# A change to a kernel

A Trainium2 kernel in Tile. Each change is traced through the code before it is run; then its result is given, and at the end why.

## The inputs

From the reference program:

~~~python
D_MODEL = 1024
BATCH = 1
SEQ = 256
DEPTH = 4
GRID_W = 64
CTX_LEN = 256
N_MIXERS = 3
D_FF = 4 * D_MODEL
RMS_EPS = 1e-6
ROPE_BASE = 10000.0
Q_BLOCK = 128
FOURIER_GROUPS = 4
DIFF_HEADS = D_MODEL // 128
DIFF_HEAD_DIM = D_MODEL // (2 * DIFF_HEADS)
DIFF_V_DIM = 2 * DIFF_HEAD_DIM
MLA_HEADS = 16
MLA_NOPE_DIM = 64
MLA_ROPE_DIM = 32
MLA_V_DIM = 64
MLA_Q_RANK = 256
MLA_KV_RANK = 128
MLA_DOWN = MLA_Q_RANK + MLA_KV_RANK + MLA_ROPE_DIM
N_FOURIER = (DEPTH + 2) // 3
N_DIFF = (DEPTH + 1) // 3
N_MLA = DEPTH // 3
DEPTH_2 = 1
N_META = 16
MIX_WIDTH = D_MODEL
POOL_WIDTH = MIX_WIDTH // 2
POOL_WINDOWS = (2, 4, 8, 16)
N_POOL_GROUPS = 4
POOL_GROUP = POOL_WIDTH // N_POOL_GROUPS
GLA_HEADS = 4
GLA_VDIM = MIX_WIDTH - POOL_WIDTH
GLA_HEAD_V = GLA_VDIM // GLA_HEADS
GLA_KDIM = GLA_VDIM // 2
GLA_HEAD_K = GLA_KDIM // GLA_HEADS
GATE_RANK = 16
GATE_NORMALIZER = 16.0
CHUNK = 64
N_GROUPS = 4
EXPERTS_PER_GROUP = 4
N_EXPERTS = N_GROUPS * EXPERTS_PER_GROUP
EPS = 1e-6
def setup_inputs(seed=0):
    out = dict(first_inputs(seed))
    for name, value in second_inputs(seed + 1).items():
        if name != "x":
            out[name + "_2"] = value
    return out
def setup_inputs(seed=0):
    import zlib
    import numpy as np
    out = dict(_drawn_inputs(seed))
    spreads = {}
    factors = {'diff_lambda_q1': 7.6,
     'diff_subln_g': 3.131,
     'mla_q_norm_g': 8.0,
     'mla_kv_norm_g': 8.0,
     'b_router_group_2': 21.829,
     'b_router_expert_2': 4.819}
    for name, (base, spread) in spreads.items():
        noise = np.random.default_rng([zlib.crc32(name.encode()), seed]).standard_normal(out[name].shape)
        drawn = base * np.exp(spread * noise) if base else spread * noise
        out[name] = __import__('jax').numpy.asarray(drawn.astype(out[name].dtype))
    for name, factor in factors.items():
        out[name] = (out[name] * factor).astype(out[name].dtype)
    return out
~~~

## The kernel

This version passes the check below. Parts that the changes do not touch are left out, as marked.

~~~python
import math
from contextlib import ExitStack
from itertools import chain
import numpy as np
import concourse.bass as bass
import concourse.tile as tile
from concourse import mybir
from concourse.masks import make_identity
F32 = mybir.dt.float32
F32R = mybir.dt.float32r
I32 = mybir.dt.int32
AF = mybir.ActivationFunctionType
ALU = mybir.AluOpType
AX = mybir.AxisListType
PSUM = bass.MemoryType.PSUM
P = 128
D = 1024
NT = D // P
LAT = 256
TOK = 512
FF = 4096
EPS = 1e-6
UC = 1024
BANKS = {"a": 3, "b": 2, "w": 3}
HL_BUFS = 5
RAW_BUFS = 4
META = 16
MORE = 3
SEQ2 = META + LAT
KINDS = ("fourier", "diff", "mla", "fourier")
LAM_INIT = 0.8 - 0.6 * math.exp(-0.3 * 1)
CHUNK_ENDS = (15, 79, 143, 207, 271)
ALL = (0, 1, 2, 3, 4)
def _rows(w, kt):
    n = w.shape[1]
    return w.reshape(kt, P, n).transpose(1, 0, 2).reshape(P, kt * n)
def _cols(v):
    v = v.reshape(v.shape[:-1] + (v.shape[-1] // P, P))
    return np.moveaxis(v, -1, 0)
def _fourier_rows():
    idx = []
    for g in range(4):
        idx += [g * 256 + j for j in range(P)]
        idx += [g * 256 + (P if j == 0 else 256 - j) for j in range(P)]
    return idx
def _weight_units(stages):
    u = []
    def mt(name, layer, m, n=P, kt=8, c0=None):
        c0 = m * P if c0 is None else c0
        u.append((kt * n, lambda i: _rows(i[name][layer][:, c0:c0 + n], kt)))
    def mlp(l):
        def a(c):
            for m in range(4 * c, 4 * c + 4):
                mt("mlp_w1", l, m)
        def b(c):
            for q in range(4):
                u.append((UC, lambda i, q=q: _rows(
                    i["mlp_w2"][l][c * 512:(c + 1) * 512, q * 256:(q + 1) * 256], 4)))
        a(0)
        for c in range(8):
            if c + 1 < 8:
                a(c + 1)
            b(c)
# ... lines 64 to 89 left out
def _rope_pair(w):
    return np.concatenate([w, w[:, np.arange(32) ^ 8]], axis=1)
def _mla_q(w, q):
    w = w.reshape(256, 16, 96)
    out = []
    for h in range(4 * q, 4 * q + 4):
        parts = [w[:, h, :64], w[:, h, 64:], w[:, h, 64 + (np.arange(32) ^ 8)]]
        out += parts if h % 2 == 0 else parts[::-1]
    return np.concatenate(out, axis=1)
def _mla_kv(w, q):
    w = w.reshape(P, 16, 2, 64)[:, 4 * q:4 * q + 4]
    return np.concatenate([w[:, :, 0].reshape(P, 256), w[:, :, 1].reshape(P, 256)], axis=1)
# ... lines 102 to 117 left out
EXPERT_UNITS = 16 * 6
def _rope(rows, dim):
    n = dim // 4
    f = np.float32(10000.0) ** (-np.arange(n, dtype=np.float32) / np.float32(n))
    t = np.arange(rows * 64)
    ang = np.stack([(t // 64).astype(np.float32)[None] * f[:, None],
                    (t % 64).astype(np.float32)[None] * f[:, None]])
    cos, sin = np.cos(ang), np.sin(ang)
    c = np.stack([cos, cos], axis=1).reshape(dim, -1)
    s = np.stack([-sin, sin], axis=1).reshape(dim, -1)
    return c.astype(np.float32), s.astype(np.float32)
def _tables():
# ... lines 130 to 145 left out
    t["rope_diff"] = np.concatenate([np.tile(c, (2, 1)), np.tile(s, (2, 1))], axis=1)
# ... lines 147 to 153 left out
    t["iota"] = np.tile(np.arange(1, P + 1, dtype=np.float32)[None], (P, 1))
# ... lines 155 to 186 left out
    ws = np.zeros((len(units), P, UC), np.float32)
# ... lines 188 to 193 left out
class Weights:
    def __init__(s, b, widths):
        s.b, s.widths = b, list(widths)
        s.rows = [u * P for u in range(len(widths))]
        s.loaded = s.done = s.taken = s.freed = 0
        s.raw, s.hl = {}, {}
        s.part, s.step = 0, 512
        s.more, s.start = [], 0
    def widen(s, more):
        s.more, s.start = more, s.loaded
    def load(s):
        while s.loaded < len(s.widths) and s.loaded < s.done + RAW_BUFS + len(s.more):
            u = s.loaded
            k = (u - s.start) % (RAW_BUFS + len(s.more)) - RAW_BUFS
            if k < 0:
                s.raw[u] = s.b.fix.tile([P, UC], F32, name=f"raw{u}", tag="raw", bufs=RAW_BUFS)
            else:
                s.raw[u] = s.more[k]
            w = s.widths[u]
            step = 512 if s.more and u == s.start else w
            for c in range(0, w, step):
                s.b.nc.sync.dma_start(s.raw[u][:, c:c + step], s.b.a["ws"][bass.ds(s.rows[u], P), c:c + step])
            s.loaded += 1
    def piece(s):
# ... lines 218 to 220 left out
        if s.part == 0:
            s.hl[u] = tuple(s.b.fix.tile([P, UC], F32R, name=f"{n}{u}", tag=n, bufs=HL_BUFS)
# ... lines 223 to 235 left out
    def tick(s, n=3):
        for _ in range(n):
            if not s.piece():
                break
    def take(s):
        u = s.taken
        while s.done <= u:
            assert s.piece()
        s.taken += 1
        return s.hl[u]
    def free(s, n=1):
        for _ in range(n):
            del s.hl[s.freed]
            s.freed += 1
class Builder:
    def __init__(s, ctx, tc, a, out, stages, dump):
        s.ctx, s.tc, s.nc, s.a, s.out, s.dump = ctx, tc, tc.nc, a, out, dump
        nc = s.nc
        s.fix = ctx.enter_context(tc.tile_pool(name="fix", bufs=1))
        s.ps = ctx.enter_context(tc.tile_pool(name="ps", bufs=1, space=PSUM))
# ... lines 256 to 259 left out
        s.x = s.fix.tile([P, NT, TOK], F32, name="x")
# ... lines 261 to 266 left out
        s.ident = s.fix.tile([P, P], F32, name="ident")
        make_identity(nc, s.ident)
        s.ones = s.fix.tile([P, 32], F32, name="ones")
        nc.vector.memset(s.ones, 1.0)
        t = s.fix.tile([P, TOK], F32, name="thirty", tag="tmp", bufs=4)
        nc.vector.memset(t, 1.0 / 32)
        s.thirty_r = s.fix.tile([P, P], F32R, name="thirty_r")
        nc.vector.tensor_copy(s.thirty_r, t[:, :P])
        s.eps = s.fix.tile([P, 1], F32, name="eps")
        nc.vector.memset(s.eps, EPS)
        s.hhi = s.fix.tile([P, NT, TOK], F32R, name="hhi")
        s.hlo = s.fix.tile([P, NT, TOK], F32R, name="hlo")
        s.csilu = s.fix.tile([P, NT, 32], F32, name="csilu")
        nc.vector.memset(s.csilu, 0.0)
        nc.scalar.activation(s.csilu[:, :, 0:2], s.cond, AF.Silu)
        s.modt, s.amod = {}, {}
        s.acc = {}
    def const(s, name, shape, pool=None, dt=F32):
        t = (pool or s.fix).tile(shape, dt, name=f"c_{name}")
        v = t
        if len(shape) == 3:
            v = t.rearrange("p a b -> p (a b)")
        src = s.a[name]
        if len(src.shape) == 3:
            src = src.rearrange("p a b -> p (a b)")
        s.nc.sync.dma_start(v, src)
        return t
    def bank(s, name, tag):
        return s.ps.tile([P, TOK], F32, name=name, tag=tag, bufs=BANKS[tag])
    def split(s, src, hi, lo):
        s.nc.scalar.copy(hi, src)
        s.nc.vector.tensor_sub(lo, src, hi.bitcast(F32))
    def mm(s, out, terms, start=True, stop=True):
        n = len(terms)
        for i, (lh, ll, rh, rl) in enumerate(terms):
            f, l = start and i == 0, stop and i == n - 1
            s.nc.tensor.matmul(out, lh, rh, start=f, stop=False)
            s.nc.tensor.matmul(out, ll, rh, start=False, stop=False)
            s.nc.tensor.matmul(out, lh, rl, start=False, stop=l)
    def streams(s, n):
        return [(r, slice(r * LAT, (r + 1) * LAT)) for r in range(n // LAT)]
    def sq_acc(s, src, q=0):
        n = src.shape[-1]
        k, acc, last = s.acc.get(q, (0, None, None))
        tag, bufs = ("acc", 2) if k == 0 else ("sq", 3)
        new = s.fix.tile([P, SEQ2], F32, name="sq", tag=tag, bufs=bufs)[:, :n]
# ... lines 313 to 320 left out
    def row_rsqrt(s, accs, n, ch, name, tag="b"):
# ... lines 322 to 328 left out
        rs = s.fix.tile([P, 4], F32, name=f"rs_{name}", tag="rs", bufs=4)
# ... lines 330 to 338 left out
    def rsqrt(s, out, src, scale):
        nc, (p, w) = s.nc, src.shape
        v = s.fix.tile([P, 4], F32, name="rsv", tag="rsv", bufs=4)[:p, :w]
        q = s.fix.tile([P, 4], F32, name="rsq", tag="rsq", bufs=4)[:p, :w]
        nc.scalar.activation(q, src, AF.Sqrt, bias=s.eps[:p], scale=scale)
        nc.vector.tensor_scalar(v, src, scale, EPS, op0=ALU.mult, op1=ALU.add)
        nc.vector.reciprocal(q, q)
        nc.vector.tensor_mul(v, v, q)
        nc.vector.scalar_tensor_tensor(v, v, -0.5, q, op0=ALU.mult, op1=ALU.mult)
        nc.vector.scalar_tensor_tensor(out, v, 1.5, q, op0=ALU.add, op1=ALU.mult)
    def rstd(s, n, name, q=0):
        _, acc, last = s.acc.pop(q)
        return s.row_rsqrt([acc, last], n, D, name)
    def norm_h(s, q, a, b, name):
        nc = s.nc
        r = s.rstd(LAT, f"{name}{q}", q)
        c = slice(q * LAT, (q + 1) * LAT)
        for ct in range(NT):
            u = s.fix.tile([P, LAT], F32, name="u", tag="u", bufs=3)
            hi, lo = s.hhi[:, ct, c], s.hlo[:, ct, c]
            nc.vector.scalar_tensor_tensor(u, s.x[:, ct, c], a[:, ct, q:q + 1], r[:, :LAT], op0=ALU.mult, op1=ALU.mult)
            nc.scalar.activation(hi, u, AF.Identity, bias=b[:, ct, q:q + 1])
            nc.vector.scalar_tensor_tensor(lo, u, b[:, ct, q:q + 1], hi.bitcast(F32), op0=ALU.add, op1=ALU.subtract)
    def norm_mix(s, l):
        return lambda q: s.norm_h(q, s.amod[l][:, 0], s.modt[l][:, 0:8], f"mix{l}")
    def norm_mlp(s, l):
        return lambda q: s.norm_h(q, s.amod[l][:, 1], s.modt[l][:, 24:32], f"mlp{l}")
    def mod_steps(s, l, pool, parts=range(6), bufs=4):
        nc = s.nc
        raws, order = {}, [(c, kt) for c in parts for kt in range(NT)]
        def load(i):
            if i < len(order):
                c, kt = order[i]
                raws[i] = pool.tile([P, UC], F32, name=f"mw{l}_{c}{kt}", tag="mraw", bufs=bufs)
                s.mod_dma = nc.sync.dma_start(raws[i], s.a["mod_w"][l, kt * P:(kt + 1) * P, c * UC:(c + 1) * UC])
        if l not in s.modt:
            s.modt[l] = s.fix.tile([P, 48, 2], F32, name=f"modt{l}", tag="modt", bufs=2)
            s.amod[l] = s.fix.tile([P, 2, NT, 2], F32, name=f"amod{l}", tag="amod", bufs=2)
        modt, amod = s.modt[l], s.amod[l]
        for i in range(bufs):
            load(i)
        i = 0
        for c in parts:
            ps = s.bank(f"mod{l}_{c}", "a")
            for kt in range(NT):
                w = raws.pop(i)
                for j in range(4):
                    nc.tensor.matmul(ps[32 * j:32 * j + 32, :LAT], s.csilu[:, kt, :], w[:, j * LAT:(j + 1) * LAT],
                                     start=kt == 0, stop=kt == NT - 1, skip_group_check=True)
                load(i + bufs)
                i += 1
                if kt % 2:
                    yield
            sb = s.fix.tile([P, TOK], F32, name=f"modsb{l}_{c}", tag="tmp", bufs=4)
            nc.scalar.copy(sb[:, :LAT], ps[:, :LAT])
            yield
            tp = s.bank(f"modtp{l}_{c}", "b")
            for q in range(2):
                nc.tensor.transpose(tp[:, q * P:(q + 1) * P], sb[:, q * P:(q + 1) * P], s.ident)
            v = tp[:, :LAT].rearrange("p (q j x) -> p j q x", q=2, j=4)
            ct = slice(8 * c, 8 * c + 8)
            nc.vector.tensor_add(modt[:, ct].rearrange("p (j q) x -> p j q x", q=2), v[:, :, :, 0:2],
                                 s.mod_b[:, l, ct].rearrange("p (j q) -> p j q", q=2).unsqueeze(3).to_broadcast([P, 4, 2, 2]))
            if c in (1, 4):
                g = (s.g_mix, s.g_mlp)[c // 4]
                nc.vector.scalar_tensor_tensor(amod[:, c // 4], modt[:, ct], 1.0,
                                               g[:, l, :].unsqueeze(2).to_broadcast([P, NT, 2]), op0=ALU.add, op1=ALU.mult)
            yield
    def residual(s, ct, ps, gates, streams, stats=True):
        for q, c in streams:
            s.nc.vector.scalar_tensor_tensor(s.x[:, ct, c], ps[:, c], gates[:, ct, q:q + 1], s.x[:, ct, c],
                                             op0=ALU.mult, op1=ALU.add)
            if stats:
                s.sq_acc(s.x[:, ct, c], q)
                if stats == "last":
                    s.gain_last(ct)
    def gain_last(s, ct):
        v = s.x[:, ct, LAT:]
        s.nc.scalar.activation(v, s.x[:, ct, :LAT], AF.Copy, scale=s.g_last[:, 0, ct:ct + 1])
        s.sq_acc(v, 1)
    def gemm_k8(s, n, evac, mts=8, head=3, tail=0, src=None, after=None, late=False):
        hi, lo = src or (s.hhi, s.hlo)
        streams = s.streams(n)
        def part(ps, u, c, ks):
            s.mm(ps[:, c], [(u[0][:, k * P:(k + 1) * P], u[1][:, k * P:(k + 1) * P], hi[:, k, c], lo[:, k, c])
                            for k in ks], start=0 in ks, stop=NT - 1 in ks)
        if head:
            us = [s.w.take() for _ in range(head)]
            pss = [s.bank(f"gk{m}", "wwwaa"[m]) for m in range(head)]
            for c in [slice(0, n)] if late else [c for _, c in streams]:
                for k in range(NT):
                    for u, ps in zip(us, pss):
                        part(ps, u, c, [k])
            s.w.free(head)
            for m in range(head):
                evac(m, pss[m], streams)
                s.w.tick()
        if n == LAT:
            tail = 0
        for m in range(head, mts - tail):
            u, ps = s.w.take(), s.bank(f"gk{m}", "w")
            part(ps, u, slice(0, n), range(NT))
            s.w.free()
            evac(m, ps, streams)
            s.w.tick()
        if tail:
            us = [s.w.take() for _ in range(tail)]
            for q, c in streams:
                for z, u in enumerate(us):
                    m = mts - tail + z
                    ps = s.bank(f"gk{m}_{q}", "wa"[q])
                    part(ps, u, c, range(NT))
                    if q == len(streams) - 1:
                        s.w.free()
                    evac(m, ps, [(q, c)])
                    if q == len(streams) - 1:
                        s.w.tick()
                if after:
                    after(q)
        elif after:
            after(0)
    def mlp(s, l, n, filler, after):
        nc = s.nc
        gates = s.modt[l][:, 40:48]
        streams = s.streams(n)
        with s.tc.tile_pool(name=f"mlp{l}", bufs=1) as ph:
            fill = filler(ph)
            hid = {}
            def up(c):
                hid[c] = tuple(ph.tile([P, 4, n], F32R, name=f"hid{q}_{c}", tag=f"hid{q}", bufs=2)
                               for q in range(2))
                def evac(m, ps, _):
                    r = s.fix.tile([P, TOK], F32, name="relu", tag="tmp", bufs=4)
                    s.anchor = nc.scalar.activation(r[:, :n], ps[:, :n], AF.Relu).ins
                    q = s.fix.tile([P, TOK], F32, name="relu2", tag="tmp", bufs=4)
                    nc.scalar.activation(q[:, :n], r[:, :n], AF.Square)
                    s.split(q[:, :n], hid[c][0][:, m], hid[c][1][:, m])
                    if c or l == 0:
                        next(fill, None)
                s.gemm_k8(n, evac, mts=4, head=3 if c == 0 else 0)
            def part(ps, u, m, hl, c):
                s.mm(ps[:, c], [(u[0][:, k * 256 + m * P:][:, :P], u[1][:, k * 256 + m * P:][:, :P],
                                 hl[0][:, k, c], hl[1][:, k, c]) for k in range(4)])
            def down(c):
                hl = hid.pop(c)
                for z in range(4):
                    u = s.w.take()
                    for m in range(2):
                        ps = s.bank(f"dn{c}_{z}{m}", "a")
                        part(ps, u, m, hl, slice(0, n))
                        if m == 1:
                            s.w.free()
                        s.residual(2 * z + m, ps, gates, streams, stats=c == 7 and ("last" if l == 3 else True))
                        s.w.tick(2)
                    next(fill, None)
            def last_down(c):
                hl = hid.pop(c)
                us = [s.w.take() for _ in range(4)]
                for q, cols in streams:
                    for m in range(NT):
                        ps = s.bank(f"dn{c}_{m}{q}", "a")
                        part(ps, us[m // 2], m % 2, hl, cols)
                        if q == 1 and m % 2:
                            s.w.free()
# ... lines 503 to 523 left out
    def warm_sqrt(s):
        t = s.fix.tile([P, 1], F32, name="warm", tag="warm", bufs=2)
        s.nc.scalar.activation(t, s.eps, AF.Sqrt)
    def biased(s, gb, gates):
        def evac(ct, ps, streams):
            for q, c in streams:
                t = s.fix.tile([P, LAT], F32, name="y", tag="u", bufs=3)
                s.nc.scalar.activation(t, ps[:, c], AF.Identity, bias=gb[:, ct, q:q + 1], scale=gates[:, ct, q:q + 1])
                s.nc.vector.tensor_add(s.x[:, ct, c], s.x[:, ct, c], t)
                s.sq_acc(s.x[:, ct, c], q)
        return evac
    def fourier(s, l, n, fill):
        nc, j = s.nc, l // 3
        modt = s.modt[l]
        with s.tc.tile_pool(name=f"four{l}", bufs=1) as ph:
# ... lines 539 to 541 left out
            for name, w in (("dft_ch", 768), ("dft_seq", 1024)):
                raw = ph.tile([P, 1024], F32, name=f"raw_{name}", tag="rawtab", bufs=1)
                nc.sync.dma_start(raw[:, :w], s.a[name])
                hi = ph.tile([P, w], F32R, name=f"{name}_hi")
                lo = ph.tile([P, w], F32R, name=f"{name}_lo")
# ... lines 547 to 550 left out
            gb = ph.tile([P, NT, 2], F32, name="gb")
            fhi = ph.tile([P, NT, n], F32R, name="fhi")
            flo = ph.tile([P, NT, n], F32R, name="flo")
            nt = n // P
            ab = {}
            def stage1(g):
                hi = ph.tile([P, nt, 258], F32R, name=f"abh{g}", tag="abh", bufs=2)
                lo = ph.tile([P, nt, 258], F32R, name=f"abl{g}", tag="abl", bufs=2)
                ab[g] = (hi, lo)
                for t in range(nt):
                    ps = s.bank(f"s1_{g}{t}", "a")
                    c = slice(t * P, (t + 1) * P)
                    s.mm(ps[:, :258], [(s.hhi[:, 2 * g + k, c], s.hlo[:, 2 * g + k, c], chh[:, k], chl[:, k])
                                       for k in range(2)])
                    s.split(ps[:, :258], hi[:, t], lo[:, t])
                    next(fill, None)
            def stage2(g):
# ... lines 568 to 579 left out
                sp = ph.tile([P, n], F32, name="sp", tag="sp", bufs=1)
                sq = ph.tile([P, n], F32, name="sq2", tag="sq2", bufs=1)
                nc.scalar.copy(sp, pp[:, :n])
                nc.scalar.copy(sq, pq[:, :n])
                for k, (src, sc, other) in enumerate(((sq, 1, pp), (sp, 0, pq))):
                    f = s.fix.tile([P, TOK], F32, name="f", tag="tmp", bufs=4)
# ... lines 586 to 589 left out
            for g in range(4):
# ... lines 591 to 593 left out
                s.w.tick()
            for _ in fill:
                pass
            nc.vector.tensor_mul(gb, modt[:, 16:24, :], fb[:, j, :].unsqueeze(2).to_broadcast([P, NT, 2]))
            s.gemm_k8(n, s.biased(gb, modt[:, 16:24]), src=(fhi, flo), after=s.norm_mlp(l))
    def fourier_first(s):
        nc = s.nc
        H = P + 1
        with s.tc.tile_pool(name="first", bufs=1) as ph:
            xt = ph.tile([P, 4, D], F32, name="xt", tag="big")
            for q in range(4):
                nc.sync.dma_start(xt[:, q], s.a["x0"][:, q * D:(q + 1) * D])
            tabs = {}
            for name, w in (("dft_half", 516), ("dft_ch", 768)):
                raw = ph.tile([P, 768], F32, name=f"raw_{name}", tag="rawtab")[:, :w]
                nc.sync.dma_start(raw, s.a[name])
                tabs[name] = hl = [ph.tile([P, w], F32R, name=f"{name}{q}") for q in range(2)]
                s.split(raw, *hl)
            half, ch = ([v.rearrange("p (k c) -> p k c", k=2) for v in tabs[n]] for n in ("dft_half", "dft_ch"))
            m1 = s.const("m1", [P, 3], ph)
            fb = s.const("four_b", [P, 2, NT], ph)
            s.mod_b = s.const("mod_b", [P, 4, 48])
            s.g_mix = s.const("g_mix", [P, 4, NT])
            s.g_mlp = s.const("g_mlp", [P, 4, NT])
            s.g_last = s.const("g_last", [P, 2, NT])
            fill = s.mod_steps(0, ph, range(5))
            next(fill)
            xn = [v.rearrange("p a b -> p (a b)").rearrange("p (t c) -> p t c", t=4) for v in (s.hhi, s.hlo)]
            ss = ph.tile([P, 4], F32, name="ss")
            rs = ph.tile([P, 4], F32, name="rs0")
            for t in range(4):
                for z in range(2):
                    q = s.fix.tile([P, TOK], F32, name="sq", tag="tmp", bufs=4)
# ... lines 627 to 633 left out
                for u in (t - 1, t):
                    for z in range(2):
                        c = slice(z * TOK, (z + 1) * TOK)
                        q = s.fix.tile([P, TOK], F32, name="xn", tag="tmp", bufs=4)
# ... lines 638 to 644 left out
            W = 258
            F = ph.tile([P, NT, 2, W], F32, name="F", tag="big")
            for ct in range(NT):
                c = slice(ct * P, (ct + 1) * P)
                for r in range(2):
                    ps = s.bank(f"sd{ct}{r}", "w")
                    s.mm(ps[:, :W], [(xn[0][:, 2 * r + t, c], xn[1][:, 2 * r + t, c], half[0][:, t], half[1][:, t])
                                     for t in range(2)])
                    nc.scalar.copy(F[:, ct, r], ps[:, :W])
                next(fill)
            for _ in range(4):
                next(fill)
            modt = s.modt[0]
            Fm = [ph.tile([P, NT, 2, W], F32R, name=f"Fm{z}") for z in range(2)]
            b16 = ph.tile([P, NT, 2], F32, name="b16")
            nc.vector.tensor_scalar(b16, modt[:, 0:8], 16.0, None, op0=ALU.mult)
            c0 = ph.tile([P, NT, 2], F32, name="c0")
            nc.vector.tensor_mul(c0, F[:, :, :, 0], s.amod[0][:, 0])
            nc.vector.tensor_add(c0, c0, b16)
            s.split(c0, Fm[0][:, :, :, 0], Fm[1][:, :, :, 0])
            for ct in range(NT):
                for r in range(2):
                    hi, lo, v = (t[:, ct, r, 1:] for t in (*Fm, F))
                    a = s.amod[0][:, 0, ct, r:r + 1]
                    nc.scalar.activation(hi, v, AF.Copy, scale=a)
                    nc.vector.scalar_tensor_tensor(lo, v, a, hi.bitcast(F32), op0=ALU.mult, op1=ALU.subtract)
                if ct < 5:
                    next(fill)
            with s.tc.issue_after(s.mod_dma.ins):
                s.w.load()
            for g in range(4):
# ... lines 676 to 685 left out
                sp, sq = (ph.tile([P, 2, H], F32, name=n, tag=n) for n in ("sp", "sq0"))
                rpq = ph.tile([P, 2, 2, H], F32, name="rpq", tag="rawtab")
                rp, rq = rpq[:, 0], rpq[:, 1]
                nc.scalar.activation(sp, vp, AF.Copy, scale=m1[:, 0:1])
                nc.scalar.copy(sq, vq)
                nc.scalar.copy(rp[:, :, 0:P - 1], vp[:, :, P - 1:0:-1])
                nc.scalar.copy(rq[:, :, 0:P - 1], vq[:, :, P - 1:0:-1])
                fa, fb_ = (s.fix.tile([P, 2, LAT], F32, name=n, tag="tmp", bufs=4) for n in ("fa", "fb"))
                stt = nc.vector.scalar_tensor_tensor
                m = slice(0, P - 1)
                stt(fa[:, :, 0:H], sq, m1[:, 1:2], vp, op0=ALU.mult, op1=ALU.add)
                nc.vector.tensor_add(fb_[:, :, 0:H], sp, vq)
                stt(fa[:, :, H:], rq[:, :, m], m1[:, 0:1], rp[:, :, m], op0=ALU.mult, op1=ALU.add)
                nc.vector.tensor_scalar(rp[:, :, m], rp[:, :, m], m1[:, 0:1], None, op0=ALU.mult)
                stt(fb_[:, :, H:], rq[:, :, m], m1[:, 2:3], rp[:, :, m], op0=ALU.mult, op1=ALU.add)
# ... lines 701 to 705 left out
            gb = ph.tile([P, NT, 2], F32, name="gb")
            nc.vector.tensor_mul(gb, modt[:, 16:24, :], fb[:, 0, :].unsqueeze(2).to_broadcast([P, NT, 2]))
            biased = s.biased(gb, modt[:, 16:24])
            def evac(*a):
                biased(*a)
                next(fill, None)
            s.warm_sqrt()
            s.gemm_k8(TOK, evac, tail=3, after=s.norm_mlp(0))
    def diff(s, l, n, fill):
        nc = s.nc
        for _ in fill:
            pass
        modt = s.modt[l]
        with s.tc.tile_pool(name="diff", bufs=1) as ph:
# ... lines 720 to 723 left out
            lam = ph.tile([P, 4], F32, name="lam")
# ... lines 725 to 730 left out
            o = ph.tile([P, 8, TOK], F32, name="o")
# ... lines 732 to 735 left out
            def project_first():
                us = [s.w.take() for _ in range(3)]
                pss = [s.bank(f"pj0{q}", "w") for q in range(3)]
                for q, c in s.streams(TOK):
                    for k in range(NT):
                        for (wh, wl), ps in zip(us, pss):
                            s.mm(ps[:, c], [(wh[:, k * P:(k + 1) * P], wl[:, k * P:(k + 1) * P], s.hhi[:, k, c],
                                             s.hlo[:, k, c])], start=k == 0, stop=k == NT - 1)
                s.w.free(3)
                return pss
            def project(h, which, ps=None):
# ... lines 747 to 752 left out
                r = s.fix.tile([P, TOK], F32, name="pr", tag="tmp", bufs=4)
# ... lines 754 to 757 left out
                if which == 2:
                    vt[h] = tuple(ph.tile([P, 4, P], F32R, name=f"v{h}{q}", tag=f"v{q}", bufs=3) for q in range(2))
                    s.w.tick()
                    return r
                hi, lo = qk[h, which] = tuple(ph.tile([P, TOK], F32R, name=f"qk{h}{which}{q}", tag=f"qk{which}{q}",
                                                      bufs=2) for q in range(2))
                sw = s.fix.tile([P, LAT], F32, name="sw", tag="u", bufs=3)
# ... lines 765 to 770 left out
            def v_turn(h, r):
                tp = s.bank(f"vt{h}", "b")
                for k in range(4):
                    nc.tensor.transpose(tp[:, k * P:(k + 1) * P], r[:, k * P:(k + 1) * P], s.ident)
                s.split(tp.rearrange("p (k e) -> p k e", k=4), *vt[h])
            def softmax(h, qt):
# ... lines 777 to 780 left out
                st = ph.tile([P, 3, 2, nq], F32, name="st", tag=f"st{nq}", bufs=3)
                e = []
                for m in range(2):
# ... lines 784 to 790 left out
                    e.append(ph.tile([P, nq, nk], F32, name=f"e{m}", tag=f"e{m}", bufs=2 - m))
# ... lines 792 to 795 left out
                p = pp[h, qt] = ph.tile([P, nq, nk], F32, name=f"p{h}{qt}", tag=f"p{qt}", bufs=2)
# ... lines 797 to 801 left out
            def turn(h, qt):
                key = "l" if qt < 2 else "c"
                if (h, key) not in pt:
                    pt[h, key] = tuple(ph.tile([P, 4 if qt < 2 else 2, LAT], F32R, name=f"pt{key}{h}{q}",
# ... lines 806 to 820 left out
            def pv(h):
                ps = s.bank(f"o{h}", "b")
                vh, vl = vt.pop(h)
                (lh, ll), (ch, cl) = pt.pop((h, "l")), pt.pop((h, "c"))
                s.mm(ps[:, :LAT], [(vh[:, k], vl[:, k], lh[:, k], ll[:, k]) for k in range(4)])
                s.mm(ps[:, LAT:], [(vh[:, k + 2], vl[:, k + 2], ch[:, k], cl[:, k]) for k in range(2)])
                nc.scalar.copy(o[:, h], ps)
            rn = {}
            def rnorm(g, heads):
                ss = s.bank(f"ss{g}", "b")
                for j, h in enumerate(heads):
                    q = s.fix.tile([P, TOK], F32, name="osq", tag="tmp", bufs=4)
                    nc.scalar.activation(q, o[:, h], AF.Square)
                    nc.tensor.matmul(ss[32 * j:32 * j + 32, :], s.ones, q, start=True, stop=True, skip_group_check=True)
                r = ph.tile([P, TOK], F32, name="rn", tag="e0", bufs=2)
                rows = slice(0, 32 * len(heads))
                nc.scalar.activation(r[rows], ss[rows], AF.Sqrt, bias=s.eps[rows], scale=1.0 / P)
                nc.vector.reciprocal(r[rows], r[rows])
                rn[g] = tuple(ph.tile([P, TOK], F32R, name=f"rn{g}{q}", tag=f"rnp{q}", bufs=1) for q in range(2))
                s.split(r[rows], rn[g][0][rows], rn[g][1][rows])
            def normed(h, r=None):
                g, j = divmod(h, 4)
                if r is None:
                    r = s.bank(f"rb{h}", "b")
                    q = slice(32 * j, 32 * j + 32)
                    nc.tensor.matmul(r, s.thirty_r[q, :], rn[g][0][q], start=True, stop=False)
                    nc.tensor.matmul(r, s.thirty_r[q, :], rn[g][1][q], start=False, stop=True)
                t = s.fix.tile([P, TOK], F32, name="on", tag="tmp", bufs=4)
                nc.vector.scalar_tensor_tensor(t, o[:, h], subg, r, op0=ALU.mult, op1=ALU.mult)
                s.split(t, s.hhi[:, h], s.hlo[:, h])
            def project_v(h):
                v_turn(h, project(h, 2))
# ... lines 853 to 874 left out
            q = s.fix.tile([P, TOK], F32, name="osq", tag="tmp", bufs=4)
# ... lines 876 to 879 left out
    def mla(s, l, n, fill):
        nc = s.nc
        for _ in fill:
            pass
        modt = s.modt[l]
        with s.tc.tile_pool(name="mla", bufs=1) as ph:
# ... lines 886 to 900 left out
            cq = ph.tile([P, 2, LAT], F32, name="cq", tag="e", bufs=6)
            ckv = ph.tile([P, TOK], F32, name="ckv", tag="e", bufs=6)
            kr = ph.tile([P, TOK], F32, name="kr", tag="e", bufs=6)
            nc.scalar.copy(ckv, pss[2])
            a1 = s.fix.tile([P, TOK], F32, name="a1", tag="tmp", bufs=4)
# ... lines 906 to 908 left out
            a2 = s.fix.tile([P, TOK], F32, name="a2", tag="tmp", bufs=4)
            nc.scalar.activation(a2, cq.rearrange("p a b -> p (a b)"), AF.Square)
            rkv = s.row_rsqrt([a1], TOK, P, "kv")
            t = s.fix.tile([P, TOK], F32, name="ckn", tag="tmp", bufs=4)
            nc.vector.scalar_tensor_tensor(t, ckv, gkv, rkv, op0=ALU.mult, op1=ALU.mult)
            kvh, kvl = (ph.tile([P, TOK], F32R, name=f"kv{q}") for q in range(2))
            s.split(t, kvh, kvl)
            rq = s.row_rsqrt([a2[:, :LAT], a2[:, LAT:]], LAT, 2 * P, "q", "a")
            cqh, cql = (ph.tile([P, 2, LAT], F32R, name=f"cq{q}") for q in range(2))
            for q in range(2):
                t = s.fix.tile([P, TOK], F32, name="cqn", tag="tmp", bufs=4)
# ... lines 920 to 924 left out
            keys = [[tuple(ph.tile([P, TOK], F32R, name=f"k{b}{j}{q}") for q in range(2)) for j in range(2)]
# ... lines 926 to 929 left out
            krr = [ph.tile([32, TOK], F32R, name=f"krr{q}", tag="e", bufs=6) for q in range(2)]
# ... lines 931 to 943 left out
            def values(g):
                ws["q"], ws["kv"] = s.w.take(), s.w.take()
                wh, wl = ws["kv"]
                vs[g] = v = s.x[:, g % 2 * 4:g % 2 * 4 + 4, LAT:]
                for k in range(0, 4, 2):
                    ps = s.bank(f"v{g}{k}", "w")
                    for z in range(2):
                        tk = slice((k + z) * P, (k + z + 1) * P)
                        s.mm(ps[:, z * LAT:(z + 1) * LAT], [(kvh[:, tk], kvl[:, tk], wh[:, 256:512], wl[:, 256:512])])
                    nc.scalar.copy(v[:, k:k + 2], ps.rearrange("p (z c) -> p z c", z=2))
            def project(h):
# ... lines 955 to 972 left out
                q32 = s.fix.tile([P, TOK], F32, name="q32", tag="tmp", bufs=4)
# ... lines 974 to 977 left out
                qp = tuple(ph.tile([P, TOK], F32R, name=f"q{h}{q}", tag=f"q{q}", bufs=2) for q in range(2))
# ... lines 979 to 981 left out
            def softmax(h, qt):
                qh, ql = qs[h]
                kh, kl = keys[h // 2 % 2][h % 2]
                c = slice(qt * P, (qt + 1) * P)
                ps = s.bank(f"s{h}{qt}", "a")
                s.mm(ps, [(qh[:, c], ql[:, c], kh, kl)])
                st = ph.tile([P, 1], F32, name="st", tag="st", bufs=4)
                nc.vector.reduce_max(st, ps, axis=AX.X, negate=True)
                e = pp[h, qt] = ph.tile([P, TOK], F32, name=f"e{h}{qt}", tag="e", bufs=6)
                nc.scalar.activation(e, ps, AF.Exp, bias=st, accum_out=sums[:, qt, h:h + 1])
            def turn(h, qt):
                if qt == 0:
                    pt[h] = ph.tile([P, 4, LAT], F32, name=f"pt{h}", tag="pt", bufs=4)
                p = pp.pop((h, qt))
                tp = s.bank(f"tp{h}{qt}", "b")
                for k in range(4):
                    nc.tensor.transpose(tp[:, k * P:(k + 1) * P], p[:, k * P:(k + 1) * P], s.ident)
                nc.vector.tensor_copy(pt[h][:, :, qt * P:(qt + 1) * P], tp.rearrange("p (k e) -> p k e", k=4))
            sums = ph.tile([P, 2, 16], F32, name="sums")
            def pv(h):
# ... lines 1002 to 1008 left out
                o32 = s.fix.tile([P, LAT], F32, name="o32", tag="u", bufs=3)
                nc.scalar.copy(o32, ps[:, :LAT])
                r = s.bank(f"rs{h}", "b")
                rs = ph.tile([P, 2, 2], F32, name="rsum", tag="rsum", bufs=2)
                nc.vector.reciprocal(rs, sums[:, :, h:h + 2])
                rx = ph.tile([P, 4, 64], F32, name="rx", tag="rx", bufs=2)
# ... lines 1015 to 1033 left out
    def second(s):
        nc = s.nc
        with s.tc.tile_pool(name="tail", bufs=1) as tl:
            h = [tl.tile([P, D], F32, name=f"ht{t}") for t in range(2)]
            g = s.const("g_ffn", [P, D], tl)
            s.gT = s.const("g_ffnT", [P, NT], tl)
            s.router = s.const("router", [P, NT * 20], tl)
            rs = tl.tile([P, 2], F32, name="rs_ffn")
            with s.tc.tile_pool(name="second", bufs=1) as ph:
                state = s.mix_second(ph, h, g, rs)
            with s.tc.tile_pool(name="moe", bufs=1) as mo:
                s.ffn_second(mo, h, rs, *state)
    def meta_tokens(s):
        nc = s.nc
        meta = s.fix.tile([P, TOK], F32, name="meta", tag="tmp", bufs=4)
# ... lines 1049 to 1059 left out
    def mix_second(s, ph, h, g, r_ffn):
        nc = s.nc
        s.yhi = ph.tile([P, NT, LAT], F32R, name="yhi")
        s.ylo = ph.tile([P, NT, LAT], F32R, name="ylo")
# ... lines 1064 to 1071 left out
        rs = s.fix.tile([P, 4], F32, name="rs_mix2", tag="rs", bufs=4)
        v = s.fix.tile([P, 4], F32, name="v_mix2", tag="rs", bufs=4)
# ... lines 1074 to 1082 left out
        for ct in range(NT):
            t = s.fix.tile([P, LAT], F32, name="u2", tag="u", bufs=3)
# ... lines 1085 to 1093 left out
        with s.tc.tile_pool(name="mixers", bufs=1) as mx:
            s.mixers(mx)
        return s.out_second(h, g, r_ffn)
    def out_second(s, h, g, rs):
        nc = s.nc
        n = [[v[:, 4 * t:4 * t + 4, LAT:] for v in (s.hhi, s.hlo)] for t in range(2)]
        ss = s.fix.tile([P, 4], F32, name="ss", tag="rs", bufs=4)
        nT = {}
        def finish(t, z, ps):
# ... lines 1103 to 1107 left out
            nT[t, z] = q = s.fix.tile([P, TOK], F32, name="nT", tag="tmp", bufs=4)
            j = s.fix.tile([P, TOK], F32, name="sqr", tag="tmp", bufs=4)
# ... lines 1110 to 1116 left out
        def spread(t, z):
            s.split(nT[t, z].rearrange("p (k t) -> p k t", k=4), s.hhi[:, 4 * z:4 * z + 4, t * P:(t + 1) * P],
                    s.hlo[:, 4 * z:4 * z + 4, t * P:(t + 1) * P])
        def router(t, z):
            for k in range(4):
                nc.tensor.matmul(lg[:, t * 20:t * 20 + 20], nT[t, z][:, k * P:(k + 1) * P],
                                 s.router[:, (4 * z + k) * 20:(4 * z + k + 1) * 20],
                                 start=t + z + k == 0, stop=t * 8 + z * 4 + k == 15)
        def by_token(t, z):
            q = s.fix.tile([P, TOK], F32, name="n", tag="tmp", bufs=4)
            nc.vector.tensor_mul(q, h[t][:, z * 512:(z + 1) * 512], g[:, z * 512:(z + 1) * 512])
            s.split(q.rearrange("p (a b) -> p a b", a=2), *(v[:, 2 * z:2 * z + 2] for v in n[t]))
# ... lines 1129 to 1156 left out
    def ffn_second(s, mo, h, rs, lg, n, later):
# ... lines 1158 to 1161 left out
        ss = mo.tile([P, 4], F32, name="ss_out")
        halves = [(z, t, h[t][:, z * 512:(z + 1) * 512]) for z in range(2) for t in range(2)]
        for z, t, v in halves:
            j = s.fix.tile([P, TOK], F32, name="sqr", tag="tmp", bufs=4)
# ... lines 1166 to 1171 left out
        r = mo.tile([P, 2], F32, name="r_out")
# ... lines 1173 to 1177 left out
    def mixers(s, mx):
        nc = s.nc
        new = lambda shape, name, dt=F32, **k: mx.tile(shape, dt, name=name, **k)
# ... lines 1181 to 1188 left out
        ps = s.bank("glr", "w")
# ... lines 1190 to 1223 left out
        def tile8(m):
            wh, wl = s.w.take()
            ps = s.bank(f"win{m}", "w")
            s.mm(ps[:, :SEQ2], [(wh[:, k * P:(k + 1) * P], wl[:, k * P:(k + 1) * P], s.hhi[:, k, :SEQ2],
                                 s.hlo[:, k, :SEQ2]) for k in range(NT)])
            s.w.free()
            return ps
        v = new([P, 2, 512], "v")
        vm = new([16, 512], "vm")
        def turn(src, j, dst, dstm):
            c = slice(j * P, (j + 1) * P)
            tp = s.bank(f"t2_{j}", "b")
            nc.tensor.transpose(tp[:16, 0:P], src[:, 0:16], s.ident)
            for t in range(2):
                nc.tensor.transpose(tp[:, (t + 1) * P:(t + 2) * P], src[:, META + t * P:META + (t + 1) * P], s.ident)
            nc.scalar.copy(dstm[:, c], tp[:16, 0:P])
            nc.scalar.copy(dst[:, :, c], tp[:, P:3 * P].rearrange("p (t e) -> p t e", t=2))
        vs = []
        for j in range(4):
# ... lines 1243 to 1245 left out
            t = s.fix.tile([P, TOK], F32, name="v32", tag="tmp", bufs=4)
# ... lines 1247 to 1251 left out
        kt = new([P, 2, LAT], "kt")
# ... lines 1253 to 1273 left out
        def pooled(g):
# ... lines 1275 to 1283 left out
            t = s.fix.tile([P, TOK], F32, name="pm", tag="tmp", bufs=4)
# ... lines 1285 to 1330 left out
        for h in range(4):
            q = s.fix.tile([P, TOK], F32, name="osq", tag="tmp", bufs=4)
# ... lines 1333 to 1340 left out
        for g in range(4):
# ... lines 1342 to 1344 left out
            t = s.fix.tile([P, TOK], F32, name="py", tag="tmp", bufs=4)
# ... lines 1346 to 1349 left out
        for h in range(4):
# ... lines 1351 to 1357 left out
            t = s.fix.tile([P, TOK], F32, name="on", tag="tmp", bufs=4)
# ... lines 1359 to 1363 left out
    def first_of_max(s, pool, sel, val, mx, name):
        nc, n = s.nc, val.shape[1]
        nc.vector.tensor_tensor(sel, val, mx.unsqueeze(2).to_broadcast([P, n, 4]), op=ALU.is_equal)
        top = pool.tile([P, n], F32, name=f"top_{name}")
        nc.vector.tensor_mul(sel, sel, s.four.unsqueeze(1).to_broadcast([P, n, 4]))
        nc.vector.reduce_max(top, sel, axis=AX.X)
        nc.vector.tensor_tensor(sel, sel, top.unsqueeze(2).to_broadcast([P, n, 4]), op=ALU.is_equal)
    def route(s, mo, lg_ps, rs, later):
# ... lines 1372 to 1377 left out
        ones = mo.tile([P, P], F32, name="ones128")
        nc.vector.memset(ones, 1.0)
        new = lambda shape, name: mo.tile([P] + shape, F32, name=name)
        s.w.widen([s.x[:, 2 * k:2 * k + 2].rearrange("p a b -> p (a b)") for k in range(4)] +
                  [mo.tile([P, UC], F32, name=f"more{k}") for k in range(MORE)])
# ... lines 1383 to 1393 left out
        ps = s.bank("rank", "b")
# ... lines 1395 to 1397 left out
        at = mo.tile([1, 4], I32, name="at")
# ... lines 1399 to 1404 left out
        base = len(s.w.widths) * P
        def add(e, lo, hi):
            for q in range(lo, hi):
                s.w.rows.append(regs[e // 4] + (base + P * (e % 4 * 6 + q)))
                s.w.widths.append(UC)
        def register(p):
            regs.append(nc.values_load(at[0:1, p:p + 1], engines=[mybir.EngineType.SP], min_val=0, max_val=top))
# ... lines 1412 to 1441 left out
    def slots(s, mo, gs, gl, el, mx, place, ps, upto, ones, iota, rs):
        nc = s.nc
        new = lambda shape, name: mo.tile([P] + shape, F32, name=name)
# ... lines 1445 to 1475 left out
        tmp, slot, in0, big = new([2, 4], "rtmp"), new([2, 3], "slot"), new([2, 4], "in0"), new([2, 1], "big")
        perm = [mo.tile([P, 3, P], F32R, name=f"perm{t}") for t in range(2)]
# ... lines 1478 to 1488 left out
    def experts(s, mo, perm, comb, large, rs, n, h):
        nc, w = s.nc, s.w
        tile = lambda shape, name, dt=F32R, bufs=1: mo.tile(shape, dt, name=name, tag=name, bufs=bufs)
# ... lines 1492 to 1497 left out
        def gather(ct):
            ps = s.bank(f"ga{ct}", "w")
            for t in range(2):
                for q in range(2):
                    nc.tensor.matmul(ps[:, :3 * P], n[t][q][:, ct // 2, ct % 2 * P:ct % 2 * P + P], perm[t].rearrange("p g s -> p (g s)"),
                                     start=t + q == 0, stop=t + q == 2)
            s.split(ps[:, :3 * P], small[0][:, ct], small[1][:, ct])
# ... lines 1505 to 1517 left out
        def up(e):
# ... lines 1519 to 1527 left out
            for b, ps in zip(blocks(e), pss):
                a = s.fix.tile([P, LAT], F32, name="sg", tag="u", bufs=3)
# ... lines 1530 to 1544 left out
            def product(b, z, k, u):
                hi, lo = hid[e, b]
                c = slice(z * 512, (z + 1) * 512)
                s.mm(ys[b][z], [(hi[:, k * P:(k + 1) * P], lo[:, k * P:(k + 1) * P], u[0][:, c], u[1][:, c])],
                     start=e % 4 + k == 0, stop=e % 4 + k == 4)
# ... lines 1550 to 1588 left out
    def run(s):
        nc, st = s.nc, s.stages
        none = lambda ph: iter(())
        if st[0] > 0:
            s.w.load()
            if st[0] < 4:
                with s.tc.tile_pool(name="start", bufs=1) as pool:
                    for _ in s.mod_steps(st[0], pool):
                        pass
            for q, c in s.streams(TOK if st[0] < 3 else LAT):
# ... lines 1599 to 1604 left out
        for k, l in enumerate(st):
# ... lines 1606 to 1612 left out
            else:
                getattr(s, KINDS[l])(l, TOK if l < 3 else LAT, iter(()))
            nxt = st[k + 1] if k + 1 < len(st) else 4
            filler, after = none, lambda q: None
            if nxt < 4:
                filler, after = (lambda ph, nxt=nxt: s.mod_steps(nxt, ph)), s.norm_mix(nxt)
                if l == 0:
                    filler = lambda ph, f=filler: chain(s.mod_steps(0, ph, (5,)), f(ph))
            s.mlp(l, TOK if l < 2 else LAT, filler, after)
        if s.dump:
            for ct in range(NT):
                nc.sync.dma_start(s.out[:, ct * TOK:(ct + 1) * TOK], s.x[:, ct, :])
def build(tc, a, out, stages=ALL, dump=False):
    with ExitStack() as ctx:
        Builder(ctx, tc, a, out, stages, dump).run()
def kernel(**inputs):
    import concourse.bacc as bacc
    from concourse.bass_utils import run_bass_kernel_spmd
    a = prepare({k: np.asarray(v) for k, v in inputs.items()})
    nc = bacc.Bacc("TRN2", target_bir_lowering=False, num_devices=1)
    aps = {k: nc.dram_tensor(k, v.shape, mybir.dt.from_np(v.dtype), kind="ExternalInput").ap() for k, v in a.items()}
    out = nc.dram_tensor("out", (LAT, D), F32, kind="ExternalOutput").ap()
    with tile.TileContext(nc) as tc:
        build(tc, aps, out)
    r = run_bass_kernel_spmd(nc, [a], core_ids=[0])
    return np.asarray(r.results[0]["out"]).reshape(1, LAT, D)
~~~

## The check

Each version is built for the chip and then run in the instruction-level simulator with its race detector on. The run must end, and the outputs must be finite and agree with the reference within bounds. A version can fail by a data race, a semaphore race, a deadlock, NaN or inf, wrong values, a read of memory that it has not written, or a refusal by the build. The simulator fills memory that was never written with NaN and refuses most reads of bytes that still belong to an earlier tile. Tile gives a tile its slot at its first write; tiles of one tag take their slots in the order in which the code first writes them, while other ready work may be reordered; a deadlock over slots is found when the kernel is built. The race detector takes semaphore waits and drains, with what follows from them, as order. Queue order serves between TensorE's matmuls and transposes, except in the row-tile case below; on another engine it does not order a compute instruction's write after an earlier compute instruction's read, whatever the distance. It also counts as data races, when nothing orders them, two engines on one PSUM bank and 32-partition quadrant, reads included; two matmuls from different row tiles of one tiling mode into one bank and quadrant; and two Pool instructions in which different Q7 cores both read or both write the same 16 partitions, the cores being counted from each operand's start partition. A wait on an engine's compute instruction covers its earlier compute instructions. Most reads of SBUF or PSUM bytes last written under another tensor's name are refused, padding included.

## Change 1, to the kernel above

~~~diff
--- before.py
+++ after.py
@@ -1,4 +1,5 @@
 import math
+from collections import deque
 from contextlib import ExitStack
 from itertools import chain
 import numpy as np
@@ -363,46 +364,46 @@
         return lambda q: s.norm_h(q, s.amod[l][:, 0], s.modt[l][:, 0:8], f"mix{l}")
     def norm_mlp(s, l):
         return lambda q: s.norm_h(q, s.amod[l][:, 1], s.modt[l][:, 24:32], f"mlp{l}")
-    def mod_steps(s, l, pool, parts=range(6), bufs=4):
+    def mod_steps(s, l, pool, parts=((0, 1), (2, 3), (4, 5)), bufs=4):
         nc = s.nc
-        raws, order = {}, [(c, kt) for c in parts for kt in range(NT)]
-        def load(i):
-            if i < len(order):
-                c, kt = order[i]
-                raws[i] = pool.tile([P, UC], F32, name=f"mw{l}_{c}{kt}", tag="mraw", bufs=bufs)
-                s.mod_dma = nc.sync.dma_start(raws[i], s.a["mod_w"][l, kt * P:(kt + 1) * P, c * UC:(c + 1) * UC])
+        raws, order = deque(), deque((c, kt) for part in parts for kt in range(NT) for c in part)
+        def load():
+            if order:
+                c, kt = order.popleft()
+                raws.append(pool.tile([P, UC], F32, name=f"mw{l}_{c}{kt}", tag="mraw", bufs=bufs))
+                s.mod_dma = nc.sync.dma_start(raws[-1], s.a["mod_w"][l, kt * P:(kt + 1) * P, c * UC:(c + 1) * UC])
         if l not in s.modt:
             s.modt[l] = s.fix.tile([P, 48, 2], F32, name=f"modt{l}", tag="modt", bufs=2)
             s.amod[l] = s.fix.tile([P, 2, NT, 2], F32, name=f"amod{l}", tag="amod", bufs=2)
         modt, amod = s.modt[l], s.amod[l]
-        for i in range(bufs):
-            load(i)
-        i = 0
-        for c in parts:
-            ps = s.bank(f"mod{l}_{c}", "a")
+        for _ in range(bufs):
+            load()
+        for part in parts:
+            m = len(part)
+            n = m * LAT
+            ps = s.bank(f"mod{l}_{part[0]}", "a")
             for kt in range(NT):
-                w = raws.pop(i)
+                ws = [raws.popleft() for _ in part]
                 for j in range(4):
-                    nc.tensor.matmul(ps[32 * j:32 * j + 32, :LAT], s.csilu[:, kt, :], w[:, j * LAT:(j + 1) * LAT],
+                    nc.tensor.matmul(ps[32 * j:32 * j + 32, :n], s.csilu[:, kt, :], ws[j * m // 4][:, j * n % UC:j * n % UC + n],
                                      start=kt == 0, stop=kt == NT - 1, skip_group_check=True)
-                load(i + bufs)
-                i += 1
-                if kt % 2:
-                    yield
-            sb = s.fix.tile([P, TOK], F32, name=f"modsb{l}_{c}", tag="tmp", bufs=4)
-            nc.scalar.copy(sb[:, :LAT], ps[:, :LAT])
+                for _ in part:
+                    load()
+                yield
+            sb = s.fix.tile([P, TOK], F32, name=f"modsb{l}_{part[0]}", tag="tmp", bufs=4)
+            nc.scalar.copy(sb[:, :n], ps[:, :n])
             yield
-            tp = s.bank(f"modtp{l}_{c}", "b")
-            for q in range(2):
+            tp = s.bank(f"modtp{l}_{part[0]}", "b")
+            for q in range(2 * m):
                 nc.tensor.transpose(tp[:, q * P:(q + 1) * P], sb[:, q * P:(q + 1) * P], s.ident)
-            v = tp[:, :LAT].rearrange("p (q j x) -> p j q x", q=2, j=4)
-            ct = slice(8 * c, 8 * c + 8)
-            nc.vector.tensor_add(modt[:, ct].rearrange("p (j q) x -> p j q x", q=2), v[:, :, :, 0:2],
-                                 s.mod_b[:, l, ct].rearrange("p (j q) -> p j q", q=2).unsqueeze(3).to_broadcast([P, 4, 2, 2]))
-            if c in (1, 4):
-                g = (s.g_mix, s.g_mlp)[c // 4]
-                nc.vector.scalar_tensor_tensor(amod[:, c // 4], modt[:, ct], 1.0,
-                                               g[:, l, :].unsqueeze(2).to_broadcast([P, NT, 2]), op0=ALU.add, op1=ALU.mult)
+            v = tp[:, :n].rearrange("p (q j x) -> p j q x", q=2 * m, j=4)
+            ct = slice(8 * part[0], 8 * part[0] + 8 * m)
+            nc.vector.tensor_add(modt[:, ct].rearrange("p (j q) x -> p j q x", j=4), v[:, :, :, 0:2],
+                                 s.mod_b[:, l, ct].rearrange("p (j q) -> p j q", j=4).unsqueeze(3).to_broadcast([P, 4, 2 * m, 2]))
+            for k, g in ((1, s.g_mix), (4, s.g_mlp)):
+                if k in part:
+                    nc.vector.scalar_tensor_tensor(amod[:, k // 4], modt[:, 8 * k:8 * k + 8], 1.0,
+                                                   g[:, l, :].unsqueeze(2).to_broadcast([P, NT, 2]), op0=ALU.add, op1=ALU.mult)
             yield
     def residual(s, ct, ps, gates, streams, stats=True):
         for q, c in streams:
@@ -616,7 +617,7 @@
             s.g_mix = s.const("g_mix", [P, 4, NT])
             s.g_mlp = s.const("g_mlp", [P, 4, NT])
             s.g_last = s.const("g_last", [P, 2, NT])
-            fill = s.mod_steps(0, ph, range(5))
+            fill = s.mod_steps(0, ph, ((0, 1), (2, 3), (4,)))
             next(fill)
             xn = [v.rearrange("p a b -> p (a b)").rearrange("p (t c) -> p t c", t=4) for v in (s.hhi, s.hlo)]
             ss = ph.tile([P, 4], F32, name="ss")
@@ -652,8 +653,9 @@
                                      for t in range(2)])
                     nc.scalar.copy(F[:, ct, r], ps[:, :W])
                 next(fill)
-            for _ in range(4):
-                next(fill)
+            next(fill)
+            with s.tc.issue_after(s.mod_dma.ins):
+                s.w.load()
             modt = s.modt[0]
             Fm = [ph.tile([P, NT, 2, W], F32R, name=f"Fm{z}") for z in range(2)]
             b16 = ph.tile([P, NT, 2], F32, name="b16")
@@ -668,10 +670,9 @@
                     a = s.amod[0][:, 0, ct, r:r + 1]
                     nc.scalar.activation(hi, v, AF.Copy, scale=a)
                     nc.vector.scalar_tensor_tensor(lo, v, a, hi.bitcast(F32), op0=ALU.mult, op1=ALU.subtract)
-                if ct < 5:
-                    next(fill)
-            with s.tc.issue_after(s.mod_dma.ins):
-                s.w.load()
+                next(fill)
+            for _ in range(2):
+                next(fill)
             for g in range(4):
                 pp, pq = s.bank(f"p{g}", "w"), s.bank(f"q{g}", "w")
                 vp, vq = (v[:, 0:2 * (H + 1)].rearrange("p (r k) -> p r k", r=2) for v in (pp, pq))
@@ -1617,7 +1618,7 @@
             if nxt < 4:
                 filler, after = (lambda ph, nxt=nxt: s.mod_steps(nxt, ph)), s.norm_mix(nxt)
                 if l == 0:
-                    filler = lambda ph, f=filler: chain(s.mod_steps(0, ph, (5,)), f(ph))
+                    filler = lambda ph, f=filler: chain(s.mod_steps(0, ph, ((5,),)), f(ph))
             s.mlp(l, TOK if l < 2 else LAT, filler, after)
         if s.dump:
             for ct in range(NT):
~~~

### Trace

**Step 1. The hunks in order.**
- Import of `deque`: host side only.
- `mod_steps`: `parts` becomes tuples of one or two chunks. Loads run through a FIFO on tag `mraw` (4 slots). PSUM `a` and `b` banks are used to width `n = m * LAT`, so is `sb` on `tmp`. It now yields on every `kt`.
- `fourier_first`, fill: `((0, 1), (2, 3), (4,))`.
- `fourier_first`, advance: four `next(fill)` become one, and `s.w.load()` moves up behind `s.mod_dma`.
- `fourier_first`, Fm loop: a `next` on all 8 trips, then two more; the old `load` place is removed.
- `run`: the layer-0 filler chains `mod_steps(0, ph, ((5,),))`.

**Step 2. Do the matmul slices cover the right weights?** With `m = 2`, `n = 512`, `ws[j * m // 4][:, j * n % UC:...]` gives j=0: `ws[0]` 0:512; j=1: `ws[0]` 512:1024; j=2: `ws[1]` 0:512; j=3: `ws[1]` 512:1024. With `m = 1` it gives `ws[0]` at 0, 256, 512, 768. Each output is 512 fp32 columns at most, which is 2048 bytes. The Trainium skill's PSUM page limits a matmul output to one 2 KiB bank, so the width fits. The four `j` write different 32-partition quadrants with K=128, so they are column tiles, not row tiles. All 128 rows of `ps` are written before `sb` copies them. Legal.

**Step 3. Does the transpose put features in the right place?** Row `32j+x`, column `q*128+p` holds feature `j*n + q*128 + p`, which is 128-chunk `j*2m + q`. `tp` holds it at column `q*128 + 32j + x`, and `"p (q j x) -> p j q x"` with `q=2m, j=4` matches `modt[:, ct]` split as `(j q)`, `j=4`. Part (2,3) covers 16:32, (4,) covers 32:40, (5,) covers 40:48. `mod_b` is broadcast to `[P, 4, 2m, 2]`, the same shape. `amod` for k=1 reads 8:16 and for k=4 reads 32:40, both inside their part. The values are right once they are written.

**Step 4. Can the load queue starve or deadlock?** For (0,1) the prefill is (0,0),(1,0),(0,1),(1,1). Trip kt=0 pops two and, after its matmuls, appends two. At kt=4 the queue again holds four. In (4,) one is popped and one loaded; near the end `if order` stops the loading with the tiles already queued. A fifth `mraw` tile reuses a slot whose four matmuls were traced before it. No starvation.

**Step 5. Does the moved `s.w.load()` wait on something later?** It writes `raw` slots that are fresh (`s.loaded` is 0 there) and follows the latest `mod_dma`. Later `mraw` loads queue behind DMAs that have no slot to wait for. No cycle appears.

**Step 6. Is layer 0's modulation ready inside `fourier_first`?** A pair takes 8 + 1 + 1 = 10 advances; the bias add runs in the tenth. Visible advances before `b16` are 1 + 8 + 1 = 10, so chunks 0 and 1 and `amod[:, 0]` are written. The Fm loop adds 8, then 2, making 20, so 16:32 is written before `gb`. Chunk 4 needs 10 more before `after(0)`. `gemm_k8` with `tail=3` calls `evac` 3 + 2 + 3 = 8 times first. The old counts were 18 visible plus 8 against 30 needed, so the left-out lines supplied at least 4; now 20 + 8 + 4 = 32 against 30. Those left-out lines cannot be counted exactly, but the margin grew by 2.

**Step 7. Is chunk 5 ready before its reader in `mlp(0)`?** The reader is `s.residual(2 * z + m, ps, gates, ...)` with `gates = s.modt[l][:, 40:48]`. The only writer of `modt[0][:, 40:48]` is the chained `((5,),)` generator, since the first generator ends at chunk 4.

Order of the phases: `_weight_units` lists `a(0)`, then for each c `a(c + 1)` and `b(c)`. `take()` hands units out in that order, so the sequence is up(0), up(1), down(0). Each `up` has `mts=4`, so four `evac` calls, each ending in `next(fill, None)` since `l == 0`. That is 4 + 4 = 8 advances before down(0).

Old generator: 4 yields over `kt` (odd ones only) + copy + add = 6 advances, and 6 ≤ 8. New generator: `yield` is unconditional, so with `m = 1` advances 1 to 8 are kt=0..7, the ninth does `nc.scalar.copy(sb...)`, and the tenth does the transposes and the `tensor_add` into 40:48. 10 > 8.

**Step 8. First trips of down(0), by hand.** z=0: m=0 and m=1 run `residual` for ct 0 and 1, reading `gates[:, 0, q:q+1]` and `gates[:, 1, q:q+1]`, which are `modt` columns 40 and 41. Only then comes `next(fill, None)`, the ninth (copy). z=1: ct 2 and 3 read columns 42 and 43, then the tenth advance writes 40:48. z=2 onward reads good values. So ct 0..3 of down(0) use gates whose writer stands later in the program.

Could scheduling save it? Tile orders by the traced accesses: the later add is a write after those reads and waits for them. Could the slot hold something useful? `modt0` is the first tile of tag `modt`, and only columns 0:40 were written; 40:48 are never-written bytes. The driver lines of `mlp` (503 to 523) are left out; only two extra advances placed there before down(0) would close the gap, and none is visible.

**Step 9. Remaining places.** Later layers take 30 advances instead of 36, the chain 40 instead of 42, so nothing there finishes later overall. `sb` on `tmp` is held across one yield with at most two `tmp` tiles from the next `evac`, within 4 slots.

**Step 10. Weighing.** Layout, banks, loads and the `fourier_first` counts close. The fault is the chunk-5 part growing from 6 to 10 advances while the first residual comes after 8. The read of `modt[0][:, 40:44]` before any write is fixed by program order on every schedule. The forecast is a read of never-written memory, with the NaN report as the nearest alternative; the doubt is an unseen advance in the left-out driver.

Verdict before the run: it reads memory that it has not written, or goes out of bounds (chance of passing: 11 in 100).

### Result

The version read memory that it had not written, or went out of bounds.

~~~text
RuntimeError: Attempt to read data for sbuf tensor modt0_114 (id: 29) accessed memory that's uninitialized
~~~

## Trying a fix

Steps 7 and 8 found this fault. The message's `modt0_114` is `modt[0]`, whose columns 40:48 the lone `((5,),)` part fills at its tenth advance, after the eight that precede down(0). The unconditional `yield` is the line at fault; a repair needs at most eight advances there.

~~~diff
--- before.py
+++ after.py
@@ -390,5 +390,6 @@
                 for _ in part:
                     load()
-                yield
+                if len(parts) > 1 or kt % 2:
+                    yield
             sb = s.fix.tile([P, TOK], F32, name=f"modsb{l}_{part[0]}", tag="tmp", bufs=4)
             nc.scalar.copy(sb[:, :n], ps[:, :n])
~~~

The lone part now takes 4 + 1 + 1 = 6 advances, so columns 40:48 are written within the eight before down(0). The chain in mlp(0) totals 36 instead of 40. The generator in `fourier_first` keeps its 30 advances, so its unguarded `next(fill)` calls meet no new end. Banks and slots are as before. What remains is a second fault hidden behind this one, in the pair layout or in the moved `s.w.load()`. Chance of passing: 83 in 100.

The patched version passed the check.

The run confirms the cure: in the simulator the lone chunk's write now comes before down(0), while the patched version was not run on a chip. All gate reads of down(0) now follow that write in the code, so Tile makes them wait for it. The patch gives up four of the eight `yield`s over `kt`, those at even `kt`, for that part only; the pairs and `(4,)` keep theirs. "a repair needs at most eight advances there" is too narrow: supplying at least ten advances before down(0) would also do. The moved `s.w.load()` was not tested alone.

## Why change 1 failed

The check's rule decides: most reads of memory that was never written are refused, these gate reads among them. In program order the gate reads of down(0) for `ct` 0 to 3 stood before their writer.

Before the change `if kt % 2:` protected these lines, with 4 + 1 + 1 = 6 advances, within the 8 that the two `up` calls supply.

On a chip. By inference, since no chip run is shown, the result would be wrong too: leftover SBUF bytes would scale the residual.

The trace in hindsight. Steps 7 and 8 decided it and hold. One detail of step 4 is false: in a pair each `mraw` tile is read by two of the trip's four matmuls, not by four. Its conclusion stands, since both are traced before the slot is loaded again.

Step 6 inferred at least 4 hidden advances from the passing kernel (18 + 8 against 30), and step 8 rested on the left-out driver of `mlp` adding fewer than two before down(0). The failing run bears out the latter. The pass of the patched version supports the `fourier_first` counts and the new pair layout in the simulator.

To carry over. When a change regroups a generator that other code advances step by step, recount its yields for every part size, the single-chunk part included. Compare the advance in which the write is issued with the advances made before the first reader.
